# A change to a kernel

A Trainium2 kernel in Tile. Each change is traced through the code before it is run; then its result is given, and at the end why.

## The reference

~~~python
import jax, jax.numpy as jnp
from jax import lax
import numpy as np
D_MODEL = 1024
BATCH = 1
SEQ = 1024
DEPTH = 1
GRID_W = 64
N_HEADS = 8
HEAD_DIM = 64
ATTN_WIDTH = N_HEADS * HEAD_DIM
CONV_WIDTH = D_MODEL // 2
CONV_K = 3
WIN_ROWS_MAX = 8
WIN_COLS = 16
Q_COL_BLOCK = 16
KEY_COL_SPAN = 32
D_FF = 4 * D_MODEL
EPS = 1e-6
NEG_INF = -1e30
PROJ_SPLITS = [ATTN_WIDTH, ATTN_WIDTH, ATTN_WIDTH, CONV_WIDTH, CONV_WIDTH, CONV_WIDTH, D_MODEL]
PROJ_WIDTH = 3 * ATTN_WIDTH + 3 * CONV_WIDTH + 2 * D_MODEL
kernel_name = "hybrid_natten2d_shortconv_gated_encoder"
def rms_norm(x, g):
    xf = x.astype(jnp.float32)
    xf = xf * lax.rsqrt(jnp.mean(xf * xf, axis=-1, keepdims=True) + EPS)
    return xf.astype(x.dtype) * g
def _na_indices(rows):
    kr = min(WIN_ROWS_MAX, rows)
    r = np.arange(rows)
    row_start = np.clip(r - kr // 2, 0, rows - kr)
    key_rows = row_start[:, None] + np.arange(kr)[None, :]
    rel_r = key_rows - r[:, None] + WIN_ROWS_MAX - 1
    ncb = GRID_W // Q_COL_BLOCK
    j = np.arange(ncb)
    cb_start = np.clip(j * Q_COL_BLOCK - WIN_COLS // 2, 0, GRID_W - KEY_COL_SPAN)
    key_cols = cb_start[:, None] + np.arange(KEY_COL_SPAN)[None, :]
    q_cols = j[:, None] * Q_COL_BLOCK + np.arange(Q_COL_BLOCK)[None, :]
    win_start = np.clip(q_cols - WIN_COLS // 2, 0, GRID_W - WIN_COLS)
    kc = key_cols[:, None, :]
    col_mask = (kc >= win_start[..., None]) & (kc < win_start[..., None] + WIN_COLS)
    rel_c = np.clip(kc - q_cols[..., None] + WIN_COLS - 1, 0, 2 * WIN_COLS - 2)
    key_tok = key_rows[:, None, :, None] * GRID_W + key_cols[None, :, None, :]
    key_tok = key_tok.reshape(rows, ncb, kr * KEY_COL_SPAN).astype(np.int32)
    mask = np.broadcast_to(col_mask[:, :, None, :], (ncb, Q_COL_BLOCK, kr, KEY_COL_SPAN))
    mask = mask.reshape(ncb, Q_COL_BLOCK, kr * KEY_COL_SPAN)
    return kr, key_tok, rel_r.astype(np.int32), rel_c.astype(np.int32), mask
def neighbourhood_attention(q, k, v, rpb):
    B, S, H, dh = q.shape
    rows = S // GRID_W
    kr, key_tok, rel_r, rel_c, mask = _na_indices(rows)
    ncb = GRID_W // Q_COL_BLOCK
    qb = q.reshape(B, rows, ncb, Q_COL_BLOCK, H, dh)
    kb = k[:, key_tok]
    vb = v[:, key_tok]
    s = jnp.einsum('brjqhd,brjkhd->bhrjqk', qb, kb).astype(jnp.float32) * (dh ** -0.5)
    bias = rpb[:, rel_r[:, None, None, :, None], rel_c[None, :, :, None, :]]
    bias = bias.reshape(H, rows, ncb, Q_COL_BLOCK, kr * KEY_COL_SPAN).astype(jnp.float32)
    s = jnp.where(jnp.asarray(mask), s + bias[None], NEG_INF)
    p = jax.nn.softmax(s, axis=-1).astype(v.dtype)
    o = jnp.einsum('bhrjqk,brjkhd->brjqhd', p, vb)
    return o.reshape(B, S, H * dh)
def short_gated_conv(cb, cc, ch, w):
    z = cc * ch
    zp = jnp.pad(z, ((0, 0), (1, 1), (0, 0)))
    conv = zp[:, :-2] * w[0] + zp[:, 1:-1] * w[1] + zp[:, 2:] * w[2]
    return cb * conv
def setup_inputs(seed: int = 0) -> dict:
    key = jax.random.key(seed)
    ks = jax.random.split(key, 16)
    f32 = jnp.float32
    def nrm(k, shape, scale):
        return jax.random.normal(k, shape, f32) * scale
    return {
        "x": nrm(ks[0], (BATCH, SEQ, D_MODEL), 1.0),
        "norm1_g": 1.0 + nrm(ks[1], (DEPTH, D_MODEL), 0.02),
        "w_in": nrm(ks[2], (DEPTH, D_MODEL, PROJ_WIDTH), D_MODEL ** -0.5),
        "q_norm_g": 1.0 + nrm(ks[3], (DEPTH, HEAD_DIM), 0.02),
        "k_norm_g": 1.0 + nrm(ks[4], (DEPTH, HEAD_DIM), 0.02),
        "rpb": nrm(ks[5], (DEPTH, N_HEADS, 2 * WIN_ROWS_MAX - 1, 2 * WIN_COLS - 1), 0.5),
        "conv_w": nrm(ks[6], (DEPTH, CONV_K, CONV_WIDTH), CONV_K ** -0.5),
        "w_attn_branch": nrm(ks[7], (DEPTH, ATTN_WIDTH, D_MODEL), ATTN_WIDTH ** -0.5),
        "w_conv_branch": nrm(ks[8], (DEPTH, CONV_WIDTH, D_MODEL), CONV_WIDTH ** -0.5),
        "w_o": nrm(ks[9], (DEPTH, D_MODEL, D_MODEL), D_MODEL ** -0.5),
        "norm2_g": 1.0 + nrm(ks[10], (DEPTH, D_MODEL), 0.02),
        "w_mlp_in": nrm(ks[11], (DEPTH, D_MODEL, D_FF), D_MODEL ** -0.5),
        "w_mlp_out": nrm(ks[12], (DEPTH, D_FF, D_MODEL), D_FF ** -0.5),
    }
def reference(x, norm1_g, w_in, q_norm_g, k_norm_g, rpb, conv_w, w_attn_branch,
              w_conv_branch, w_o, norm2_g, w_mlp_in, w_mlp_out):
    B, S, _ = x.shape
    split_pts = [int(p) for p in np.cumsum(PROJ_SPLITS)]
    for l in range(DEPTH):
        u = rms_norm(x, norm1_g[l])
        proj = u @ w_in[l]
        q, k, v, cb, cc, ch, ga, gb = jnp.split(proj, split_pts, axis=-1)
        q = rms_norm(q.reshape(B, S, N_HEADS, HEAD_DIM), q_norm_g[l])
        k = rms_norm(k.reshape(B, S, N_HEADS, HEAD_DIM), k_norm_g[l])
        v = v.reshape(B, S, N_HEADS, HEAD_DIM)
        y_a = neighbourhood_attention(q, k, v, rpb[l]) @ w_attn_branch[l]
        y_b = short_gated_conv(cb, cc, ch, conv_w[l]) @ w_conv_branch[l]
        merged = jax.nn.sigmoid(ga) * y_a + jax.nn.sigmoid(gb) * y_b
        x = x + merged @ w_o[l]
        h = rms_norm(x, norm2_g[l]) @ w_mlp_in[l]
        x = x + jnp.square(jax.nn.relu(h)) @ w_mlp_out[l]
    return x
_drawn_inputs = setup_inputs
def setup_inputs(seed=0):
    import zlib
    import numpy as np
    out = dict(_drawn_inputs(seed))
    spreads = {}
    factors = {'norm1_g': 2.842, 'q_norm_g': 22.906, 'k_norm_g': 28.354, 'norm2_g': 12.19, 'rpb': 34.065}
    for name, (base, spread) in spreads.items():
        noise = np.random.default_rng([zlib.crc32(name.encode()), seed]).standard_normal(out[name].shape)
        drawn = base * np.exp(spread * noise) if base else spread * noise
        out[name] = __import__('jax').numpy.asarray(drawn.astype(out[name].dtype))
    for name, factor in factors.items():
        out[name] = (out[name] * factor).astype(out[name].dtype)
    return out
~~~

## The kernel

This version passes the check below. Parts that the changes do not touch are left out, as marked.

~~~python
from contextlib import ExitStack
from itertools import islice
import numpy as np
import concourse.bass as bass
import concourse.tile as tile
from concourse import mybir
from concourse.bass_isa import ReduceOp
from concourse._compat import with_exitstack
F32 = mybir.dt.float32
F16 = mybir.dt.float16
BF16 = mybir.dt.bfloat16
I32 = mybir.dt.int32
AF = mybir.ActivationFunctionType
OP = mybir.AluOpType
AX = mybir.AxisListType.X
D = 1024
S = 1024
H = 8
HD = 64
FF = 4096
EPS = 1e-6
NEG = -1e30
EXP = 0x7F800000
def plan():
    def block(w, groups, per=2, tiles=8, first=0):
        return [(w, first + k, per, groups) for k in range(0, tiles, per)]
# ... lines 27 to 40 left out
def encoder_block(ctx: ExitStack, tc: tile.TileContext, x, weights, cols, gqk, g2, rel, masks, out):
    nc = tc.nc
    V, A, G, T, SP = nc.vector, nc.scalar, nc.gpsimd, nc.tensor, nc.sync
    base = ctx.enter_context(tc.tile_pool(name="base", bufs=1))
    rawp = ctx.enter_context(tc.tile_pool(name="rawp", bufs=5))
    wsp = ctx.enter_context(tc.tile_pool(name="wsp", bufs=2))
    dram = ctx.enter_context(tc.tile_pool(name="dram", bufs=1, space=bass.MemoryType.DRAM))
    psum = ctx.enter_context(tc.tile_pool(name="psum", bufs=2, space=bass.MemoryType.PSUM))
    ctx.enter_context(tc.manual_schedule())
    banks = {"d": 3, "s": 3, "o": 2}
    def bank(tag):
        return psum.tile([128, 512], F32, name="ps_" + tag, tag=tag, bufs=banks[tag])
    def bank16(tag):
        return psum.tile([128, 1024], F16, name="ps16_" + tag, tag=tag, bufs=banks[tag])
    rc = [0]
    def anybank():
        rc[0] += 1
        return bank("dsodsods"[rc[0] % 8])
    sc = base.tile([128, 512], F32, name="sc")
    sci = sc.bitcast(I32)
    area = {"keep": [0, 0, 144], "prep": [144, 144, 240], "tmp": [240, 240, 512]}
    def cols_of(kind, n):
        a = area[kind]
        if a[1] + n > a[2]:
            assert kind != "keep"
            a[1] = a[0]
        a[1] += n
        return slice(a[1] - n, a[1])
    def keep(n=1):
        return cols_of("keep", n)
    def tmp(n=1):
        return cols_of("tmp", n)
    def at(c, i, n=1):
        return slice(c.start + i, c.start + i + n)
    def mul(a, b, out=None):
        out = out or tmp(a.stop - a.start)
        V.tensor_tensor(sc[:, out], sc[:, a], sc[:, b], op=OP.mult)
        return out
    def pow2(mx, top, s, inv, floor=True, more=0):
        if floor:
            V.tensor_scalar(sc[:, mx], sc[:, mx], 1e-30, None, op0=OP.max)
            yield
        V.tensor_scalar(sci[:, inv], sci[:, mx], EXP, None, op0=OP.bitwise_and)
        yield
        V.tensor_scalar(sci[:, s], sci[:, inv], -1.0, float((254 + top) << 23), op0=OP.mult, op1=OP.add)
        V.tensor_scalar(sci[:, inv], sci[:, inv], 1.0, float(-(top + more) * (1 << 23)), op0=OP.mult, op1=OP.add)
        yield
    fg, bg = [], []
    def advance(g):
        try:
            next(g)
            return True
        except StopIteration:
            return False
    def step(n=1):
        for _ in range(n):
            for g in list(fg):
                if not advance(g):
                    fg.remove(g)
    def tick(n=1):
        for _ in range(n):
            while bg and not advance(bg[0]):
                bg.pop(0)
    def drain():
        while fg:
            step()
    def flush():
        forced[0] = True
        while bg:
            tick()
            step()
        forced[0] = False
    late, units, forced = [], [0], [False]
    ones, turn = base.tile([128, 132], BF16, name="ones"), [0]
    V.memset(ones, 1.0)
    def ones_col():
        turn[0] = (turn[0] + 1) % 4
        return ones[:, 128 + turn[0]:129 + turn[0]]
    def all_sum(a, out, bk, floor):
        T.matmul(bk[:, 0:1], ones[:, 0:128], a, start=True, stop=True)
        yield
        V.tensor_scalar(sc[:, out], bk[:, 0:1], floor, None, op0=OP.max)
        yield
    def unit(mms, post=None, steps=0, ticks=0):
        for ps, l, r, a, b in mms:
            T.matmul(ps, l, r, start=a, stop=b)
        units[0] += 1
        settle()
        if post:
            late.append(post)
        for i in range(max(steps, ticks)):
            if i < steps:
                step()
            if i < ticks:
                tick()
    def settle():
        while late:
            late.pop(0)()
    wpool = {"ws": wsp}
    loads, loaded, done, vhome = [], [0], [0], []
    def load_into(t, ch, p):
        m = ch.widths[p][0] * ch.widths[p][1]
        SP.dma_start(t, bass.AP(tensor=weights.tensor, offset=weights.offset + ch.offs[p], ap=[[m, 128], [1, m]]))
    def load_upto(n):
        while loaded[0] < min(n, len(loads)):
            ch, p = loads[loaded[0]]
            loaded[0] += 1
            t = rawp.tile([128, 1024], F32, name="raw")
            load_into(t[:, :ch.widths[p][0] * ch.widths[p][1]], ch, p)
            ch.raw.append(t)
    class Chunk:
        def __init__(self, kind, widths, tag, rows, half, more):
            self.kind, self.bank = kind, {'Q': 'o', 'K': 's', 'C': 's'}.get(kind)
            self.tag, self.rows, self.widths, self.more = tag, rows, widths, more
            self.offs = []
            self.raw, self.ready, self.half, self.pool = [], more > 0, half, () if half is None else (1,)
        def prep(self):
            n = len(self.widths)
            nk = sum(k for k, _ in self.widths)
            rm, a, b, s = (cols_of("prep", i) for i in (nk, 1, 1, 1))
            self.inv = keep()
            tot = sum(k * w for k, w in self.widths)
            if self.kind in "QKCG":
                self.parts = wsp.tile([128, 2, tot], F16, name="w16_ws", tag="ws")
                for p, (k, w) in enumerate(self.widths):
                    A.activation(self.parts[:, 1, :k * w].bitcast(BF16), self.raw[p][:, :k * w], AF.Square,
                                 accum_out=sc[:, at(rm, p)])
                    yield
                V.tensor_reduce(sc[:, a], sc[:, at(rm, 0, n)], axis=AX, op=OP.add)
                c = ones_col()
                V.tensor_tensor(c, sc[:, a], sc[:, gm2], op=OP.mult)
                for _ in range(3):
                    yield
                yield from all_sum(c, b, bank(self.bank) if self.bank else anybank(), 1e-36)
                yield from pow2_half(b, 14, s, self.inv, more=self.more)
            else:
                yield from self.largest(rm, a, b)
                yield from pow2(b, 14, s, self.inv, self.kind != "V", more=self.more)
            V.tensor_scalar(sc[:, rm], sc[:, self.rows], sc[:, s], None, op0=OP.mult)
            yield
            if self.half is not None:
                if not self.half:
                    vhome.append(wsp.tile([128, 2, 2, tot], F16, name="w16_v", tag="ws"))
                self.parts = vhome[0][:, self.half]
            elif self.kind not in "QKCG":
                self.parts = wpool[self.tag].tile([128, 2, tot], F16, name="w16_" + self.tag, tag=self.tag)
            f = o = 0
            todo = []
            for p, (k, w) in enumerate(self.widths):
                todo.append((p, [(i * w, w, rm.start + o + i) for i in range(k)], f))
                f += k * w
                o += k
            prev, scaled = None, {}
            for it in todo + [None]:
                if prev:
                    p, parts, f = prev
                    for o, m, c in parts:
                        hi, lo = (self.parts[:, w, f + o:f + o + m] for w in range(2))
                        if p in self.pool:
                            G.tensor_tensor(lo, scaled[p][:, o:o + m], hi, op=OP.subtract)
                        else:
                            V.scalar_tensor_tensor(lo, self.raw[p][:, o:o + m], sc[:, c:c + 1], hi,
                                                   op0=OP.mult, op1=OP.subtract)
                    done[0] += 1
                    load_upto(done[0] + 5)
                if it:
                    p, parts, f = it
                    if p in self.pool:
                        scaled[p] = w1p.tile([128, 1024], F32, name="scaled", bufs=1)
                        for o, m, c in parts:
                            G.tensor_scalar(scaled[p][:, o:o + m], self.raw[p][:, o:o + m], sc[:, c:c + 1], 1.0,
                                            op0=OP.mult, op1=OP.mult)
                    for o, m, c in parts:
                        A.activation(self.parts[:, 0, f + o:f + o + m], self.raw[p][:, o:o + m], AF.Copy,
                                     scale=sc[:, c:c + 1])
                prev = it
                yield
        def largest(self, rm, a, b):
            o = 0
            for p, (k, w) in enumerate(self.widths):
                V.tensor_reduce(sc[:, at(rm, o, k)], self.raw[p][:, :k * w].rearrange("p (k w) -> p k w", k=k),
                                axis=AX, op=OP.max, apply_absolute_value=True)
                o += k
                yield
            while not self.ready:
                yield
            mul(rm, self.rows, rm)
            yield
            V.tensor_reduce(sc[:, a], sc[:, rm], axis=AX, op=OP.max, apply_absolute_value=True)
            if self.kind == "V":
                c = ones_col()
                V.tensor_copy(c, sc[:, a])
                yield from all_sum(c, b, bank("o"), 1e-30)
            else:
                G.partition_all_reduce(sc[:, b], sc[:, a], 128, ReduceOp.max)
                yield
    def push(*chunks):
        for ch in chunks:
            bg.append(ch.prep())
    rowsA, rowsB, rowsM = keep(4), keep(4), keep(8)
    consts = keep(20)
    g1, gm2 = at(consts, 0, 8), keep()
    rows = {"A": lambda j: rowsA, "B": lambda j: rowsB, "O": lambda j: rowsM}
    chunks, offset = {}, 0
    for (kind, j), pieces in plan():
        ch = chunks[kind, j] = Chunk(kind, [(nk, sum(n for _, n in cs)) for _, _, nk, cs in pieces],
# ... lines 247 to 259 left out
    wqk = pqk.enter_context(tc.tile_pool(name="pqk", bufs=2, side="right"))
    w1p = pln.enter_context(tc.tile_pool(name="pln", bufs=2, side="right"))
    xt = base.tile([128, 8, D], F32, name="xt", tag="Q")
    u16 = base.tile([128, 4, 2, D], F16, name="u16", tag="K")
    def load_x(b):
        SP.dma_start(xt[:, b], x[b * 128:(b + 1) * 128, :])
    gq = wqk.tile([128, 2, HD], F32, name="gq", bufs=1)
    warm = tmp()
    V.memset(sc[:, warm], 1.0)
    A.activation(sc[:, warm], sc[:, warm], AF.Sqrt)
    load_x(0)
    SP.dma_start(sc[:, consts], cols)
    load_upto(2)
    load_x(1)
# ... lines 274 to 276 left out
    load_upto(5)
    SP.dma_start(gq.rearrange("p a d -> p (a d)"), bass.AP(tensor=gqk.tensor, offset=gqk.offset,
                                                           ap=[[0, 128], [1, 2 * HD]]))
    for b in range(4, 8):
        load_x(b)
    idi = w1p.tile([128, 128], I32, name="idi", bufs=1)
    ident = w1p.tile([128, 128], F16, name="ident", bufs=1)
    G.iota(idi, pattern=[[1, 128]], base=0, channel_multiplier=-1)
    V.tensor_scalar(ident, idi, 0.0, None, op0=OP.is_equal)
    UT = base.tile([128, 2, 8, S], F16, name="uT", tag="U")
    VT = base.tile([128, 8, 2, 512], F16, name="vT", tag="V")
    def gain(g, top, s, inv):
        m = tmp()
        V.tensor_reduce(sc[:, m], g, axis=AX, op=OP.max, apply_absolute_value=True)
        yield
        V.tensor_scalar(sc[:, m], sc[:, m], 2.0 ** -20, None, op0=OP.max)
        yield
        yield from pow2(m, top, s, inv, floor=False)
# ... lines 295 to 308 left out
    def pow2_half(ss, top, s, inv, more=0):
        V.tensor_scalar(sci[:, ss], sci[:, ss], EXP, None, op0=OP.bitwise_and)
        yield
        V.tensor_scalar(sci[:, ss], sci[:, ss], 1.0, float(1 << 23), op0=OP.mult, op1=OP.add)
        yield
        V.tensor_scalar(sci[:, ss], sci[:, ss], 1, EXP, op0=OP.logical_shift_right, op1=OP.bitwise_and)
        yield
        V.tensor_scalar(sci[:, s], sci[:, ss], -1.0, float((190 + top) << 23), op0=OP.mult, op1=OP.add)
        V.tensor_scalar(sci[:, inv], sci[:, ss], 1.0, float((64 - top - more) << 23), op0=OP.mult, op1=OP.add)
        yield
    def norm(xin, sq, u):
        ss, y = tmp(), tmp()
        A.activation(sq, xin, AF.Square, accum_out=sc[:, ss])
        yield
        yield from rstd(ss, D, y, 10)
        A.activation(u[:, 0], xin, AF.Copy, scale=sc[:, y])
        yield
        V.scalar_tensor_tensor(u[:, 1], xin, sc[:, y], u[:, 0], op0=OP.mult, op1=OP.subtract)
    def ln_trans(u16, b, dst):
        for s in range(2):
            pt = bank16("o")
            for k in range(8):
                T.transpose(pt[:, k * 128:(k + 1) * 128], u16[:, s, k * 128:(k + 1) * 128], ident)
            o = dst[:, s, :, b * 128:(b + 1) * 128]
            i = pt.rearrange("p (k t) -> p k t", k=8)
            if s == 0:
                A.activation(o, i, AF.Copy)
            else:
                V.tensor_copy(o, i)
    def ln_turn(u16, b, dst):
        SP.dma_start_transpose(dst[:, :, :, b * 128:(b + 1) * 128].rearrange("p s k t -> p (s k) t"),
                               u16.rearrange("p s k -> p (s k)"))
    PASSES = ((0, 0), (0, 1), (1, 0))
    def group(ps, pairs):
        return [(ps, l, r, i == 0, i == len(pairs) - 1) for i, (l, r) in enumerate(pairs)]
    def tok_mms(ps, act, b, ch, nk, w, c, n=512):
        return group(ps, [(act(sa, k)[:, b * 128:(b + 1) * 128], ch.parts[:, sw, k * w + c:k * w + c + n])
                          for k in range(nk) for sa, sw in PASSES])
    def ch_mms(ps, act, half, ch, nk, w, c):
        return group(ps, [(ch.parts[:, sw, k * w + c:k * w + c + 128], act(sa, k)[:, half * 512:half * 512 + 512])
                          for k in range(nk) for sw, sa in PASSES])
    actU = lambda s, k: UT[:, s, k]
    sgq, isgq = keep(), keep()
    sq = w1p.tile([128, D], F32, name="sq", bufs=1)
    ln = [norm(xt[:, b], sq, u16[:, b % 4]) for b in range(8)]
    def ln_step(b, n=1):
        for _ in range(n):
            advance(ln[b])
    def qk_gain():
        g = gq[:, 0]
        V.tensor_tensor(g, g, gq[:, 1], op=OP.mult)
        yield
        yield from gain(g, 11, sgq, isgq)
    def v_unit(b, j, steps, ticks):
        ps = bank("ds"[b % 2])
        n, c = (512, 0) if j is None else (256, 256 * j)
        def post():
            hi, lo = (VT[:, b, s, c:c + n] for s in range(2))
            A.activation(hi, ps[:, :n], AF.Copy, scale=2.0 ** -20)
            V.scalar_tensor_tensor(lo, ps[:, :n], 2.0 ** -20, hi, op0=OP.mult, op1=OP.subtract)
        w = vhome[0] if j is None else vhome[0][:, j]
        unit(group(ps[:, :n], [(UT[:, sa, k, b * 128:(b + 1) * 128], w[..., sw, k * 256:(k + 1) * 256])
                               for k in range(8) for sa, sw in PASSES]), post, steps, ticks)
# ... lines 372 to 400 left out
    for p in range(11):
# ... lines 402 to 408 left out
        for q in (p,) if p < 6 else (2 * p - 6, 2 * p - 5):
            c = q // 2 + 3
            if c < 8 and q % 2 == 0:
                ln_step(c, 2)
                ln_turn(u16[:, c % 4], c, UT)
# ... lines 414 to 418 left out
    QD = base.tile([128, 4, 2, 2, S], F16, name="qD", tag="Q")
    KD = base.tile([128, 8, S], F16, name="kD", tag="K")
    pln.close()
    base2 = ctx.enter_context(tc.tile_pool(name="base2", bufs=1))
    BT = base2.tile([128, 2, 4, S], F16, name="bT", tag="B")
    pbias = ExitStack()
    wbias = pbias.enter_context(tc.tile_pool(name="pbias", bufs=2))
    mk = wbias.tile([128, 2, 384], BF16, name="mk", bufs=1)
    SP.dma_start(mk, masks)
    cneg, cinv = keep(), keep()
    V.tensor_scalar(sc[:, cneg], sc[:, isgq], -(2.0 ** -15), None, op0=OP.mult)
    V.tensor_scalar(sc[:, cinv], sc[:, sgq], 2.0 ** 15, None, op0=OP.mult)
    def bias_load(p):
        t = wbias.tile([128, 2, 3, 128], F32, name="bias")
        SP.dma_start(t.rearrange("p e b k -> p (e b k)"), rel[p])
        m = wbias.tile([128, 2, 384], F32, name="biasm")
        return t, m
    def bias_make(t, m, e):
        te = t[:, e].rearrange("p b k -> p (b k)")
        V.scalar_tensor_tensor(te, te, sc[:, cinv], mk[:, 0], op0=OP.mult, op1=OP.add)
        G.tensor_tensor(m[:, e], te, mk[:, 1], op=OP.add)
    bias = {0: bias_load(0)}
    def qk_vec(ps, inv, kind, res):
        qs = wqk.tile([128, 512], F32, name="qs", bufs=2)
        sq = wqk.tile([128, 512], F32, name="sq", bufs=1)
# ... lines 444 to 459 left out
        t = wqk.tile([128, 8, 2, r, HD], F16, name=kind + "16")
        q4 = q3[:, :, None, :].to_broadcast([128, 8, r, HD])
        A.activation(t[:, :, 0], q4, AF.Copy)
        yield
        V.tensor_tensor(t[:, :, 1], q4, t[:, :, 0], op=OP.subtract)
        res.append(t)
    q16 = {}
    todo = [("q", b) for b in range(8)] + [("k", b) for b in range(8)]
    def finish_qk(n):
        kind, b = todo[n]
        while not q16[n]:
            step()
        dst = QD.rearrange("p a e w t -> p (a e w) t") if kind == "q" else KD
        SP.dma_start_transpose(dst[:, :, b * 128:(b + 1) * 128], q16.pop(n)[0].rearrange("p h w r d -> p (h w r d)"))
    for n, (kind, b) in enumerate(todo):
        ch = cQ if kind == "q" else cK
# ... lines 476 to 479 left out
        def post(ps=ps, kind=kind, n=n, ch=ch):
            fg.append(qk_vec(ps, ch.inv, kind, q16[n]))
# ... lines 482 to 490 left out
    def conv_start(j):
        ch = cConv[j]
        ch.cwj = cols_of("prep", 3)
        V.tensor_scalar(sc[:, ch.cwj], sc[:, at(consts, 8 + 3 * j, 3)], sc[:, ch.inv], None, op0=OP.mult)
    conv_start(0)
    first = [bank("o"), bank("o")]
    for half in range(2):
        unit(ch_mms(first[half], actU, half, cConv[0], 8, 384, 0), None, 8, 0)
        finish_qk(13 + half)
    while not q16[15]:
        step()
    settle()
# ... lines 503 to 507 left out
    w2p = p2.enter_context(tc.tile_pool(name="p2", bufs=2))
    def perm(t, half=None):
        v = t.rearrange("p (r b c) -> p b r c", r=16, b=8)
        return v if half is None else v[:, 4 * half:4 * half + 4]
    def conv_post(j, g, half, ps, d):
        ch = cConv[j]
        p3 = ps.rearrange("p (b r c) -> p b r c", b=4, r=16)
        if g == 0:
            if half == 0:
                d["z"] = w2p.tile([128, S + 2], F32, name="z", bufs=1)
# ... lines 518 to 521 left out
        if g == 1:
            zn = perm(d["z"][:, 1:S + 1], half)
            V.tensor_tensor(zn, p3, zn, op=OP.mult)
            if half == 1:
                d["cv"] = w2p.tile([128, S], F32, name="cv", bufs=1)
                conv_tail.append(conv_taps(ch, d))
            return
        while not d.get("taps"):
            yield
        cv = d["cv"]
        V.tensor_tensor(perm(cv, half), p3, perm(cv, half), op=OP.mult)
        if half == 1:
            conv_tail.append(conv_split(j, cv))
    def conv_taps(ch, d):
        z, cv, c = d["z"], d["cv"], ch.cwj
        A.activation(cv, z[:, 0:S], AF.Copy, scale=sc[:, at(c, 0)])
        yield
        yield
        V.scalar_tensor_tensor(cv, z[:, 1:S + 1], sc[:, at(c, 1)], cv, op0=OP.mult, op1=OP.add)
        yield
        G.tensor_scalar(z[:, 2:], z[:, 2:], sc[:, at(c, 2)], 1.0, op0=OP.mult, op1=OP.mult)
        yield
        G.tensor_tensor(cv, cv, z[:, 2:], op=OP.add)
        yield
        d["taps"] = True
    def conv_split(j, cv):
# ... lines 548 to 559 left out
        yield
        G.tensor_tensor(bl, perm(cv), bh, op=OP.subtract)
    def conv_mms(first):
        for j in range(4):
# ... lines 564 to 568 left out
            for g in range(3):
                for half in range(2):
                    if j == 0 and g == 0:
                        ps = first[half]
                    else:
# ... lines 574 to 577 left out
    def conv_step(n):
        conv_live.extend(conv_q)
        conv_q.clear()
        while conv_live and not advance(conv_live[0]):
            conv_live.pop(0)
        for _ in range(n):
            if conv_tail and not advance(conv_tail[0]):
                conv_tail.pop(0)
    steps = [(p, i, e) for p in range(4) for i in range(8) for e in range(2)]
    N = len(steps)
    st, obank = {}, {}
    def rng(i):
        lo, hi = max(i - 1, 0), min(i + 1, 7)
        return lo, hi - lo + 1
    def at_qk(s):
        p, i, e = steps[s]
        lo, nb = rng(i)
        ps = bank("s")
        for w in range(2):
            T.matmul(ps[:, :nb * 128], QD[:, p, e, w, i * 128:(i + 1) * 128],
                     KD[:, 2 * p + e, lo * 128:(lo + nb) * 128], start=w == 0, stop=w == 1)
        st[s] = {"ps": ps, "n": nb * 128}
    def at_max(s):
        p, i, e = steps[s]
        d = st[s]
        t, m = bias[p]
        if 0 < i < 7:
            bm = m[:, e]
        else:
            bm = (t[:, e, 1:3] if i == 0 else t[:, e, 0:2]).rearrange("p b k -> p (b k)")
        z = d["z"] = w2p.tile([128, 384], F32, name="sz", bufs=5)
        d["mx"] = tmp()
        V.tensor_tensor_reduce(z[:, :d["n"]], d["ps"][:, :d["n"]], bm, sc[:, cneg], 3.0e38, OP.add, OP.min,
                               accum_out=sc[:, d["mx"]])
    def at_exp(s):
        d = st[s]
        if s % 2 == 0:
            d["sums"] = tmp(2)
        d["sm"] = at(st[s - s % 2]["sums"], s % 2)
        z = d["z"][:, :d["n"]]
        A.activation(z, z, AF.Exp, scale=-1.0, bias=sc[:, d["mx"]], accum_out=sc[:, d["sm"]])
    def at_recip(s):
        r = tmp(2)
        V.reciprocal(sc[:, r], sc[:, st[s]["sums"]])
        V.tensor_scalar(sc[:, r], sc[:, r], 2.0 ** 14, None, op0=OP.mult)
        st[s]["r"], st[s + 1]["r"] = at(r, 0), at(r, 1)
    def at_hi(s):
        d = st[s]
        n, e = d["n"], s % 2
        P = d["P"] = w2p.tile([128, 1536], F16, name="P16") if e == 0 else st[s - 1]["P"]
        d["hi"], d["lo"] = (P[:, (2 * e + w) * n:(2 * e + w + 1) * n] for w in range(2))
        A.activation(d["hi"], d["z"][:, :n], AF.Copy, scale=sc[:, d["r"]])
    def at_lo(s):
        d = st[s]
        V.scalar_tensor_tensor(d["lo"], d["z"][:, :d["n"]], sc[:, d["r"]], d["hi"], op0=OP.mult, op1=OP.subtract)
    def at_turn(s):
        d = st[s]
        PT = d["PT"] = w2p.tile([128, 12, 128], F16, name="PT")
        SP.dma_start_transpose(PT[:, :4 * d["n"] // 128], d["P"][:, :4 * d["n"]])
    def at_pv(s):
        p, i, _ = steps[s]
        lo, nb = rng(i)
        if i % 4 == 0:
            obank[p] = bank("o")
        O = obank[p]
        seq = [(k, sp, sv) for k in range(nb) for sp, sv in PASSES]
        for n, (k, sp, sv) in enumerate(seq):
            for e in range(2):
                hd = (2 * p + e) * HD
                T.matmul(O[64 * e:64 * e + 64, (i % 4) * 128:(i % 4 + 1) * 128],
                         VT[:, lo + k, sv, hd:hd + HD], st[s]["PT"][:, (2 * e + sp) * nb + k],
                         start=n == 0, stop=n == len(seq) - 1)
        for e in range(2):
            del st[s + e]
    def at_out(s):
        p, i, _ = steps[s]
        if i % 4 == 3:
            O = obank[p]
            half = slice((i // 4) * 512, (i // 4 + 1) * 512)
            hi, lo_ = QD[:, p, 0, 0, half], QD[:, p, 0, 1, half]
            A.activation(hi, O, AF.Copy, scale=2.0 ** -14)
            V.scalar_tensor_tensor(lo_, O, 2.0 ** -14, hi, op0=OP.mult, op1=OP.subtract)
    conv = conv_mms(first)
    def emit(n):
        for ps, l, r, a, b in islice(conv, n):
            T.matmul(ps, l, r, start=a, stop=b)
    for k in range(N + 11):
        p, w = k // 16, k % 16
        if p < 3 and w == 3:
            bias[p + 1] = bias_load(p + 1)
        if p < 3 and w in (9, 11):
            bias_make(*bias[p + 1], (w - 9) // 2)
        ok = lambda d: 0 <= k - d < N
        if ok(0):
            at_qk(k)
        emit(4)
        if ok(1):
            at_max(k - 1)
        if ok(4):
            at_hi(k - 4)
        if k % 2 and ok(3):
            at_recip(k - 3)
        if ok(5):
            at_lo(k - 5)
        if k % 2 == 0 and ok(6):
            at_turn(k - 6)
        if ok(1):
            at_exp(k - 1)
        conv_step(1)
        tick(1)
        emit(4 if k % 4 == 0 else 3)
        if k % 2 == 1 and ok(9):
            at_pv(k - 9)
        if k % 2 == 0 and ok(10):
            at_out(k - 10)
    emit(1000)
    while conv_live or conv_tail or conv_q:
        conv_step(1)
    flush()
    for k in range(4):
        V.tensor_scalar(sc[:, at(rowsA, k)], sc[:, cV[k // 2].inv], 2.0 ** 20, None, op0=OP.mult)
    for ch in cA + cB:
        ch.ready = True
    p2.close()
    pbias.close()
    p3 = ExitStack()
    wpool["wa"] = wpool["wb"] = p3.enter_context(tc.tile_pool(name="wab", bufs=2))
    w3p = p3.enter_context(tc.tile_pool(name="p3", bufs=2))
    M = (base.tile([128, 8, S], F16, name="mH", tag="K"), base.tile([128, 8, S], F16, name="mL", tag="V"))
    push(cA[0], cB[0])
    actA = lambda s, k: QD[:, k, 0, s]
    actB = lambda s, k: BT[:, s, k]
    def m_split(n, m, s):
        A.activation(M[0][:, n], m, AF.Copy, scale=sc[:, s])
        yield
        V.scalar_tensor_tensor(M[1][:, n], m, sc[:, s], M[0][:, n], op0=OP.mult, op1=OP.subtract)
    def m_done(n, m):
        mx, s = tmp(), tmp()
        V.tensor_reduce(sc[:, mx], m, axis=AX, op=OP.max, apply_absolute_value=True)
        yield
        yield from pow2(mx, 14, s, at(rowsM, n))
        yield from m_split(n, m, s)
    def gate_units(n, sg, post):
        j, cc = n // 2, (n % 2) * 128
        for g in range(2):
            for half in range(2):
                ps = anybank()
                def fin(ps=ps, g=g, half=half):
                    t = sg[g, half] = w3p.tile([128, 512], F32, name=f"sg{g}")
                    A.activation(t, ps, AF.Sigmoid, scale=sc[:, cG[j].inv])
                    post(g, half, t)
                unit(ch_mms(ps, actU, half, cG[j], 8, 512, 256 * g + cc), fin, 3, 3 if n < 7 else 6)
    def branch_units(n, post):
        j, cc = n // 2, (n % 2) * 128
        for g, act, ch in ((0, actA, cA[j]), (1, actB, cB[j])):
            for half in range(2):
                ps = anybank()
                unit(ch_mms(ps, act, half, ch, 4, 256, cc),
                     lambda ps=ps, g=g, half=half, ch=ch: post(g, half, ps, sc[:, ch.inv]), 2, 1)
    for n in range(8):
        j = n // 2
        if n % 2 == 0:
            if n:
                flush()
        if n % 2 == 0 and 0 < n < 6 or n == 1:
            push(cG[j + 1], cA[j + 1], cB[j + 1])
        sg, y, mt = {}, {}, []
        def add(half, t, sg=sg, mt=mt):
            if not mt:
                mt.append(w3p.tile([128, S], F32, name="m", bufs=1))
            m = mt[0]
            V.tensor_tensor(m[:, half * 512:half * 512 + 512], sg[0, half], t, op=OP.add)
        if n < 7:
            gate_units(n, sg, lambda g, half, t: None)
            if n == 0:
                flush()
            def post(g, half, ps, iv, sg=sg, add=add):
                t = sg[g, half]
                V.scalar_tensor_tensor(t, ps, iv, t, op0=OP.mult, op1=OP.mult)
                if g == 1:
                    add(half, t)
            branch_units(n, post)
            late.append(lambda n=n, mt=mt: fg.append(m_done(n, mt[0])))
        else:
# ... lines 762 to 764 left out
            def post(g, half, ps, iv, y=y):
                y[g, half] = w3p.tile([128, 512], F32, name=f"y{g}")
                A.activation(y[g, half], ps, AF.Copy, scale=iv)
            branch_units(n, post)
            X1 = base.tile([128, 8, D], F32, name="x1", tag="Q")
            for b in range(8):
                SP.dma_start(X1[:, b], x[b * 128:(b + 1) * 128, :])
            settle()
            drain()
# ... lines 774 to 788 left out
            def post7(g, half, t, add=add):
                V.tensor_tensor(t, t, y[g, half], op=OP.mult)
                if g == 1:
                    add(half, t)
# ... lines 793 to 799 left out
    w4p = p4.enter_context(tc.tile_pool(name="p4", bufs=2))
    g2b = w4p.tile([128, D], F32, name="g2b", bufs=1)
    SP.dma_start(g2b, bass.AP(tensor=g2.tensor, offset=g2.offset, ap=[[0, 128], [1, D]]))
    U2 = (base.tile([128, 4, 2, 4, 512], F16, name="u2T", tag="U"),
          w4p.tile([128, 3, 2, 4, 512], F16, name="u2x", bufs=1))
    HS = [dram.tile([128, 7, 4, 512], F32, name=f"hs{s}") for s in range(4)]
    actM = lambda s, k: M[s][:, k]
    actU2 = lambda f, s, k: U2[f // 4][:, f % 4, s, k]
    def sums(f, sub):
        z = [f[:, i] for i in range(7)]
        for o, a, b, op in ((5, 0, 2, OP.subtract), (2, 2, 3, OP.subtract), (4, 2, 0, OP.subtract), (6, 1, 4, OP.add)):
            sub.tensor_tensor(z[o], z[a], z[b], op=op)
            yield
    sg2, isg2 = keep(), keep()
    def g2_scale():
        yield from gain(g2b, 0, sg2, isg2)
        A.activation(g2b, g2b, AF.Copy, scale=sc[:, sg2])
    pair_done, fv = [0], []
    def pair(n):
# ... lines 819 to 823 left out
        yield from rstd(ss, D, y, 7)
        while pair_done[0] < n:
            yield
        if not n or n == 3:
            fv.append(((base if n else w4p).tile([128, 7, 512], F32, name="form", tag="V" if n else "as"),
                       (wsp if n else w4p).tile([128, 7, 2, 512], F16, name="v16", tag="ws" if n else "as")))
# ... lines 830 to 835 left out
        for a, b in ((0, 4), (4, 7)):
            A.activation(v[:, a:b, 0], f[:, a:b], AF.Copy)
            yield
            V.tensor_tensor(v[:, a:b, 1], f[:, a:b], v[:, a:b, 0], op=OP.subtract)
            yield
            SP.dma_start_transpose(U2[a // 4][:, :, :, :, 128 * n:128 * n + 128]
                                   .rearrange("p f s k t -> p (f s k) t"), v[:, a:b].rearrange("p f s k -> p (f s k)"))
        pair_done[0] = n + 1
    pe_done, ready = [-2], set()
    TAGS = ((base2, "B"), (base, "K"), (base, "V"))
    tsum = {}
    def gate(i):
        while pe_done[0] < i - 2 or (i == 2 and pair_done[0] < 4):
            yield
    def need(i):
        while i not in ready:
            assert bg
            forced[0] = True
            tick()
            step()
        forced[0] = False
    def sum_of(sm):
        b, a = cols_of("prep", 1), ones_col()
        V.tensor_reduce(sc[:, b], sc[:, sm], axis=AX, op=OP.add)
        V.tensor_copy(a, sc[:, b])
        return a, units[0]
    def scale_of(am, more):
        a, mark = am
        while units[0] < mark + 3 and not forced[0]:
            yield
        b, s, inv = cols_of("prep", 1), cols_of("prep", 1), keep()
        yield from all_sum(a, b, anybank(), 1e-36)
        yield from pow2_half(b, 14, s, inv, more)
        return s, inv
    P1 = {}
    def sums1(q):
        ch = c1[q]
        while q == 2 and pair_done[0] < 4:
            yield
        if q == 0:
            tsum[0] = w4p.tile([128, 1, 4, 512], F32, name="tsum", tag="as")[:, 0]
        elif q == 1 or q % 2 == 0:
            t = wsp.tile([128, 2, 4, 512], F32, name="tsum", tag="ws")
# ... lines 879 to 892 left out
    def prep1(q):
# ... lines 894 to 898 left out
        yield
        pool, tag = TAGS[q % 3]
        P = P1[q] = pool.tile([128, 7, 2, 512], F16, name="w16_1", tag=tag)
        view = lambda a, b, w: P[:, a:b, w]
        todo = [(0, 1, r[0][:, 0:1]), (1, 3, r[1]), (3, 5, t[:, 0:2]), (5, 7, t[:, 2:4])]
        prev = None
        for it in todo + [None]:
            if prev:
                a, b, w = prev
                V.scalar_tensor_tensor(view(a, b, 1), w, sc[:, s], view(a, b, 0), op0=OP.mult, op1=OP.subtract)
                if a == 1:
                    done[0] += 2
# ... lines 911 to 921 left out
    def proj(b, half, post=None):
        ps = anybank()
        def fin():
            o = X1[:, b, 512 * half:512 * half + 512]
            V.scalar_tensor_tensor(o, ps, sc[:, cO[half].inv], o, op0=OP.mult, op1=OP.add)
            if post:
                post()
        unit(tok_mms(ps, actM, b, cO[half], 8, 512, 0), fin, 6, 3)
    def wait(n):
        for _ in range(n):
            yield
    bg.extend([sums1(0), wait(6), prep1(0)])
    for b in range(8):
        proj(b, 0)
# ... lines 936 to 946 left out
    def h_done(q):
# ... lines 948 to 953 left out
        yield from sums(f, G)
        SP.dma_start(HS[q // 4][:, :, q % 4], f)
        live.remove(q)
        if q % 4 == 3:
# ... lines 958 to 962 left out
    def quad(q, c0=0, c1=512):
        need(q)
        if c0 == 0:
            while q - 2 in live:
                step()
            live.add(q)
            AS[q] = w4p.tile([128, 7, 512], F32, name="as", tag="as")
        ps = {}
        z = [AS[q][:, i, c0:c1] for i in range(7)]
        P = P1[q]
        def prod(i, f, w):
            ps[i] = anybank()[:, c0:c1]
            return group(ps[i], [(P[:, w, sw, k * 128:k * 128 + 128], actU2(f, sa, k)[:, c0:c1])
                                 for k in range(4) for sw, sa in PASSES])
        def post5():
            A.activation(z[3], ps[5], AF.Copy)
            V.tensor_tensor(z[1], z[3], z[5], op=OP.subtract)
        def post7():
            V.tensor_tensor(z[6], ps[7], z[5], op=OP.add)
            V.tensor_tensor(z[2], ps[4], z[6], op=OP.add)
            V.tensor_tensor(z[3], z[3], z[6], op=OP.subtract)
        def post3():
            V.tensor_tensor(z[1], ps[3], z[1], op=OP.add)
            if c1 == 512:
                fg.append(h_done(q))
        for i, f, w, post in (
                (1, 0, 0, lambda: A.activation(z[4], ps[1], AF.Copy)),
                (6, 4, 5, lambda: V.tensor_tensor(z[5], ps[6], z[4], op=OP.add)),
                (5, 2, 3, post5),
                (4, 3, 6, None),
                (2, 1, 1, lambda: V.tensor_tensor(z[0], ps[2], z[4], op=OP.add)),
                (7, 5, 4, post7),
                (3, 6, 2, post3)):
            unit(prod(i, f, w), post, 2, 5)
    def whole(q):
        quad(q)
        pe_done[0] = q + 1
    while pair_done[0] < 3:
        step()
    quad(0, 0, 256)
    quad(1, 0, 256)
    while pair_done[0] < 4:
        step()
    quad(0, 256, 512)
    pe_done[0] = 1
    quad(1, 256, 512)
    pe_done[0] = 2
    for q in range(2, 14):
        whole(q)
    OPS, X2 = {}, {}
    later = {}
    def w2x_load(s):
        pool = later["pool"] if s == 1 else wsp
        X2[s] = pool.tile([128, 4, 1024], F32, name="w2x", tag="w2x" if s == 1 else "ws", bufs=1 if s == 1 else 2)
        for i in range(4):
            load_into(X2[s][:, i], c2x[s], i)
    def h_load(n):
        s, f = n // 7, ORDER[n % 7][0]
        later["h", n] = later["hf"][:, n % 4]
        SP.dma_start(later["h", n], HS[s][:, f])
    ORDER = ((0, "w11"), (4, "t2"), (1, "w21"), (5, "t3"), (2, "t1"), (3, "t4"), (6, "w22"))
    def prep2(s):
        raw, x2 = c2[s].raw, X2[s]
        w11, w12 = raw[0:2], raw[2:4]
        w21, w22 = [x2[:, i] for i in range(2)], [x2[:, i] for i in range(2, 4)]
        while not r_ready[s]:
            yield
        Rs, iR = R[s]
        sm = cols_of("prep", 6)
        j = later["junk"]
        for i in range(4):
            A.activation(j[:, :1024], raw[i], AF.Square, scale=sc[:, iR], accum_out=sc[:, at(sm, i)])
            yield
        for i in range(2):
            A.activation(j, x2[:, 2 * i:2 * i + 2].rearrange("p a c -> p (a c)"), AF.Square, scale=sc[:, iR],
                         accum_out=sc[:, at(sm, 4 + i)])
            yield
        sw, inv = yield from scale_of(sum_of(sm), 0)
        fw = keep()
        mul(iR, sw, fw)
        c2[s].inv = inv
        yield
        T2 = None
        for o, (f, name) in enumerate(ORDER):
            n = 7 * s + o
            i = 16 + n
            yield from gate(i)
            while ("h", n) not in later:
                yield
            pool, tag = TAGS[i % 3]
            P = OPS[i] = pool.tile([128, 2, 2, 2048], F16, name="ops", tag=tag)
            if n and n + 2 < 28:
                h_load(n + 2)
            hf = later.pop(("h", n)).rearrange("p k t -> p (k t)")
            A.activation(P[:, 1, 0], hf, AF.Copy, scale=sc[:, Rs])
            yield
            w = {"w11": w11, "t1": w11, "t3": w12, "w21": w21, "w22": w22}.get(name) or [T2[:, i] for i in range(2)]
            for i2 in range(2):
                A.activation(P[:, 0, 0, 1024 * i2:1024 * i2 + 1024], w[i2], AF.Copy, scale=sc[:, fw])
            V.scalar_tensor_tensor(P[:, 1, 1], hf, sc[:, Rs], P[:, 1, 0], op0=OP.mult, op1=OP.subtract)
            yield
            for i2 in range(2):
                sl = slice(1024 * i2, 1024 * i2 + 1024)
                V.scalar_tensor_tensor(P[:, 0, 1, sl], w[i2], sc[:, fw], P[:, 0, 0, sl], op0=OP.mult, op1=OP.subtract)
                yield
            ready.add(i)
            if name == "w11":
                T2 = later["t2"]()
                for i2 in range(2):
                    G.tensor_tensor(w11[i2], w11[i2], w12[i2], op=OP.add)
                    G.tensor_tensor(T2[:, i2], w11[i2], w22[i2], op=OP.add)
                    yield
            elif name == "t2":
                for i2 in range(2):
                    G.tensor_tensor(w12[i2], w12[i2], w22[i2], op=OP.add)
                yield
            elif name == "t3":
                for i2 in range(2):
                    G.tensor_tensor(T2[:, i2], T2[:, i2], w21[i2], op=OP.add)
                yield
            elif name == "t1":
                done[0] += 4
                load_upto(done[0] + 5)
                if s < 3:
                    w2x_load(s + 1)
                    bg.append(prep2(s + 1))
            yield
    def first2():
        h0 = wsp.tile([128, 2, 4, 512], F32, name="h0", tag="ws")
        w2x_load(0)
        later["h", 0] = h0[:, 0]
        SP.dma_start(h0[:, 0], HS[0][:, 0])
        later["t2"] = lambda: h0[:, 1].rearrange("p (a k) t -> p a (k t)", a=2)
        later["junk"] = g2b.bitcast(BF16)
        yield from wait(12)
    bg.append(first2())
    bg.append(prep2(0))
    whole(14)
    whole(15)
    later["hf"] = base.tile([128, 4, 4, 512], F32, name="hf", tag="U")
    h_load(1)
    h_load(2)
    settle()
    while live:
        step()
    p4.close()
    p5 = ExitStack()
    w5p = later["pool"] = p5.enter_context(tc.tile_pool(name="p5", bufs=1, reuse_waits="tile"))
    acc = {i: w5p.tile([128, 4, 512], F32, name=f"acc{i}") for i in (1, 6, 7)}
    t2 = w5p.tile([128, 2, 1024], F32, name="t2")
    later["t2"] = lambda: t2
    later["junk"] = w5p.tile([128, 2048], BF16, name="junk")
    combined = set()
    PLACE = {2: ((0, 0),), 4: ((4, 512), (0, 512)), 5: ((4, 0),), 6: ((0, 512),)}
    SUM = {0: 1, 1: 6, 3: 7}
    def combine(j, o):
        x11, x12, x21, x22 = X1[:, j, :512], X1[:, j, 512:], X1[:, j + 4, :512], X1[:, j + 4, 512:]
        a1, a6, a7 = (acc[i][:, j] for i in (1, 6, 7))
        if o == 0:
            G.tensor_tensor(x11, x11, a1, op=OP.add)
        elif o == 1:
            V.tensor_tensor(a6, a6, a1, op=OP.add)
            yield
            G.tensor_tensor(x12, x12, a6, op=OP.subtract)
        else:
            V.tensor_tensor(a7, a7, a6, op=OP.add)
            yield
            G.tensor_tensor(x22, x22, a7, op=OP.subtract)
            V.tensor_tensor(x21, x21, a7, op=OP.add)
        combined.add((j, o))
        yield
    for n in range(28):
        s, o = n // 7, n % 7
        need(16 + n)
        P = OPS.pop(16 + n)
        inv = c2[s].inv
        for j in range(4):
            bk = anybank()
            for c, m in ((0, 256), (256, 256)) if n == 27 and j == 3 else ((0, 512),):
                ps = bk[:, c:c + m]
                def post(ps=ps, j=j, o=o, s=s, c=c, m=m, inv=inv):
                    if o in SUM:
                        t = acc[SUM[o]][:, j]
                        if s == 0:
                            A.activation(t, ps, AF.Copy, scale=sc[:, inv])
                        else:
                            V.scalar_tensor_tensor(t, ps, sc[:, inv], t, op0=OP.mult, op1=OP.add)
                        if s == 3:
                            fg.append(combine(j, o))
                        return
                    before = {2: 0, 4: 3, 5: 3, 6: 1}[o]
                    while s == 3 and (j, before) not in combined:
                        step()
                    for b, d in PLACE[o]:
                        t = X1[:, b + j, d + c:d + c + m]
                        V.scalar_tensor_tensor(t, ps, sc[:, inv], t, op0=OP.mult, op1=OP.add)
                    if s == 3:
                        b, d = PLACE[o][0]
                        r = (b + j) * 128
                        SP.dma_start(out[r:r + 128, d + c:d + c + m], X1[:, b + j, d + c:d + c + m])
                unit(group(ps, [(P[:, 1, sa, 512 * k + 128 * j:512 * k + 128 * j + 128],
                                 P[:, 0, sw, 512 * k + c:512 * k + c + m]) for k in range(4) for sa, sw in PASSES]),
                     post, 2, 4)
        pe_done[0] = 17 + n
    settle()
    p5.close()
def _masks():
    r = np.arange(16)[:, None, None, None, None]
    c = np.arange(8)[None, :, None, None, None]
    bb = np.arange(3)[None, None, :, None, None]
    kr = np.arange(16)[None, None, None, :, None]
    kc = np.arange(8)[None, None, None, None, :]
    start = np.clip(r - 4, 0, 8)
    row = (kr >= start) & (kr < start + 8)
    rel = 8 * bb + kc - c
    colm = (rel >= 0) & (rel <= 15)
    full = (16, 8, 3, 16, 8)
    row, colm = (np.broadcast_to(a, full).reshape(128, 384) for a in (row, colm))
    return np.stack([np.where(a, 0.0, NEG) for a in (row, colm)], 1).astype(mybir.dt.np(mybir.dt.bfloat16))
def kernel(x, norm1_g, w_in, q_norm_g, k_norm_g, rpb, conv_w, w_attn_branch, w_conv_branch, w_o,
# ... lines 1183 to 1210 left out
    args = {k[3:]: nc.dram_tensor(k, v.shape, mybir.dt.from_np(v.dtype), kind="ExternalInput").ap()
            for k, v in arrays.items()}
    args["out"] = nc.dram_tensor("out_y", (S, D), F32, kind="ExternalOutput").ap()
# ... lines 1214 to 1219 left out
~~~

## The check

Each version is built for the chip and then run in the instruction-level simulator with its race detector on. The run must end, and the outputs must be finite and agree with the reference within bounds. A version can fail by a data race, a semaphore race, a deadlock, NaN or inf, wrong values, a read of memory that it has not written, or a refusal by the build. The simulator fills memory that was never written with NaN and refuses most reads of bytes that still belong to an earlier tile. Tile gives a tile its slot at its first write; tiles of one tag take their slots in the order in which the code first writes them, while other ready work may be reordered; a deadlock over slots is found when the kernel is built. The race detector takes semaphore waits and drains, with what follows from them, as order. Queue order serves between TensorE's matmuls and transposes, except in the row-tile case below; on another engine it does not order a compute instruction's write after an earlier compute instruction's read, whatever the distance. It also counts as data races, when nothing orders them, two engines on one PSUM bank and 32-partition quadrant, reads included; two matmuls from different row tiles of one tiling mode into one bank and quadrant; and two Pool instructions in which different Q7 cores both read or both write the same 16 partitions, the cores being counted from each operand's start partition. A wait on an engine's compute instruction covers its earlier compute instructions. Most reads of SBUF or PSUM bytes last written under another tensor's name are refused, padding included.

## Change 1, to the kernel above

~~~diff
--- before.py
+++ after.py
@@ -169,7 +169,8 @@
                 V.tensor_reduce(sc[:, a], sc[:, at(rm, 0, n)], axis=AX, op=OP.add)
                 c = ones_col()
                 V.tensor_tensor(c, sc[:, a], sc[:, gm2], op=OP.mult)
-                for _ in range(3):
+                mark = units[0]
+                while units[0] < mark + 3 and not forced[0]:
                     yield
                 yield from all_sum(c, b, bank(self.bank) if self.bank else anybank(), 1e-36)
                 yield from pow2_half(b, 14, s, self.inv, more=self.more)
@@ -683,6 +684,7 @@
             at_turn(k - 6)
         if ok(1):
             at_exp(k - 1)
+        units[0] += 1
         conv_step(1)
         tick(1)
         emit(4 if k % 4 == 0 else 3)
@@ -1047,19 +1049,23 @@
             n = 7 * s + o
             i = 16 + n
             yield from gate(i)
+            pool, tag = TAGS[i % 3]
+            P = OPS[i] = pool.tile([128, 2, 2, 2048], F16, name="ops", tag=tag)
+            if n == 1:
+                later["h", 1] = P[:, 0].rearrange("p w m -> p (w m)").bitcast(F32).rearrange("p (k t) -> p k t", k=4)
+                SP.dma_start(later["h", 1], HS[0][:, ORDER[1][0]])
+                yield from wait(8)
             while ("h", n) not in later:
                 yield
-            pool, tag = TAGS[i % 3]
-            P = OPS[i] = pool.tile([128, 2, 2, 2048], F16, name="ops", tag=tag)
-            if n and n + 2 < 28:
+            if 1 < n < 26:
                 h_load(n + 2)
             hf = later.pop(("h", n)).rearrange("p k t -> p (k t)")
             A.activation(P[:, 1, 0], hf, AF.Copy, scale=sc[:, Rs])
             yield
+            V.scalar_tensor_tensor(P[:, 1, 1], hf, sc[:, Rs], P[:, 1, 0], op0=OP.mult, op1=OP.subtract)
             w = {"w11": w11, "t1": w11, "t3": w12, "w21": w21, "w22": w22}.get(name) or [T2[:, i] for i in range(2)]
             for i2 in range(2):
                 A.activation(P[:, 0, 0, 1024 * i2:1024 * i2 + 1024], w[i2], AF.Copy, scale=sc[:, fw])
-            V.scalar_tensor_tensor(P[:, 1, 1], hf, sc[:, Rs], P[:, 1, 0], op0=OP.mult, op1=OP.subtract)
             yield
             for i2 in range(2):
                 sl = slice(1024 * i2, 1024 * i2 + 1024)
@@ -1100,11 +1106,11 @@
     whole(14)
     whole(15)
     later["hf"] = base.tile([128, 4, 4, 512], F32, name="hf", tag="U")
-    h_load(1)
     h_load(2)
     settle()
     while live:
         step()
+    h_load(3)
     p4.close()
     p5 = ExitStack()
     w5p = later["pool"] = p5.enter_context(tc.tile_pool(name="p5", bufs=1, reuse_waits="tile"))
~~~

### Trace

1. The diff, in order.
   - `Chunk.prep`, kinds Q, K, C, G: three fixed yields become a wait for `units[0]` to grow by 3, or for `forced[0]`. It sits between the write of column `c` and `all_sum`.
   - Attention loop: `units[0] += 1` per `k`.
   - `prep2`: `OPS[i]` is created before the wait for `("h", n)`. For n == 1 the half `P[:, 0]`, viewed as F32 [128, 4, 512], receives the DMA from `HS[0][:, 4]`. The `h_load` condition becomes `1 < n < 26`. The `P[:, 1, 1]` subtraction moves ahead of the weight casts.
   - Tail of phase 4: `h_load(1)` goes, and `h_load(3)` is added after the `live` loop.

2. Can the counter wait spin for ever? `units[0]` grows in `unit`, and `flush` and `need` set `forced[0] = True` before ticking. In attention, a mark taken at k = 20 is met at k = 23. The old loop yielded at 20, 21, 22 and continued at 23, so the pace there is identical. In the gate phase, `flush()` precedes every even n > 0, and n == 0 flushes before `branch_units`. The visible waits all end. The Q/K loop and `conv_mms` are partly left out, so any unforced wait there stays unseen.

3. Does the longer delay hurt `c` or the banks? `ones_col` rotates four columns, but only `bg[0]` advances, so no other chunk takes a column meanwhile. The bank is requested when `all_sum` is called, and its matmul is emitted in that same advance. Its reader `V.tensor_scalar(sc[:, out], bk[:, 0:1]...)` follows one yield later. No PSUM slot is held through the wait. The `prep` columns are taken before the wait, in unchanged order within a chunk.

4. Is the wait late enough to leave Q, K or C parts unwritten at use? In phases driven by `unit`, three units may hold more than three ticks, so preparation can slip. Phase 3 closes on `flush()`. For Q, K and C the lines that enforce readiness are left out; this is a residual risk without a printed failure.

5. Extent of the new view. `P` is [128, 2, 2, 2048] F16; `P[:, 0]` is 4096 elements, 8192 bytes, 2048 F32, or 4 × 512. `HS[0][:, ORDER[1][0]]` is [128, 4, 512] F32. Shapes and dtypes agree, and SP only copies. The view belongs to the same tile as `P`.

6. Is the slot free for that DMA? n = 1 gives i = 17, 17 % 3 = 2, tag "V". Its former holder is `P1[14]`. `gate(17)` needs `pe_done[0] >= 15`, set by `whole(14)` after all its matmuls are emitted. The DMA therefore waits only on instructions already emitted. For n = 3, i = 19, the gate needs 17, set after n = 0 has been consumed from tag "K". Every later trip, up to n = 27 (i = 43, `pe_done` 41 after n = 24), follows this rule. An early `tile()` call takes no slot before its first write.

7. Does the weight write destroy h before both reads? ACT reads `hf` into `P[:, 1, 0]`; V reads `hf` and `P[:, 1, 0]` into `P[:, 1, 1]`; only then does ACT write `P[:, 0, 0]`. V's subtraction waits for ACT's first read through `P[:, 1, 0]`, and ACT's overwrite waits for V's read. That also orders ACT's own read against its write without queue order.

8. What of the upper half, `P[:, 0, 1]`, which V read as h and V later overwrites? That V write reads `P[:, 0, 0, sl]`, produced by the ACT cast, which waited for V's first subtraction. The order closes through ACT. Without the moved subtraction, h would have been overwritten before its use.

9. Are all h tiles loaded once? n = 0 comes from `first2`, n = 1 from the new DMA, n = 2 and 3 from the main line, n = 4..27 from trips 2..25. `hf` slots: 2→2, 3→3, 4→0, 5→1, 6→2 at trip 4, after trip 2's reads were emitted. Could trip 2 call `h_load(4)` before `hf` exists? It waits for `("h", 2)`, which only the main line sets after creating `hf`. Trip 3 needs `pe_done` 17, after `h_load(3)`. `HS[0]` was written by the early quads, and its DRAM tile dependency orders the load.

10. Does n = 1 running during `whole(15)` upset other data? `T2` is bound at n = 0 to `h0[:, 1]`, and n = 1 reads it before n = 3 changes it. `prep1(15)` precedes `prep2(0)` in `bg`. `wait(8)` sits inside the generator, and `need` keeps ticking it. SP's wait on quad 14 holds back nothing quad 14 needs.

11. Weighing: no printed line yields a race, cycle or stale read. The riskiest new access is the DMA of h into `P[:, 0]` followed by weights in the same bytes; the moved `V.scalar_tensor_tensor(P[:, 1, 1], hf, ...)` closes it. What remains is pacing in left-out Q/K/C lines. The forecast is that the version will pass.

Verdict before the run: it passes the check (chance of passing: 80 in 100).

### Result

The version passed the check. It also gave the right result on a Trainium2 chip.

## Why change 1 passed

A near version produced NaN or inf:

~~~text
NonfiniteError: the PE array's copy of I-8416's weights has 11705 nonfinite elements, 71.441650390625%
~~~

From that version to this one:

~~~diff
--- before.py
+++ after.py
@@ -1063,8 +1063,8 @@
             A.activation(P[:, 1, 0], hf, AF.Copy, scale=sc[:, Rs])
             yield
+            V.scalar_tensor_tensor(P[:, 1, 1], hf, sc[:, Rs], P[:, 1, 0], op0=OP.mult, op1=OP.subtract)
             w = {"w11": w11, "t1": w11, "t3": w12, "w21": w21, "w22": w22}.get(name) or [T2[:, i] for i in range(2)]
             for i2 in range(2):
                 A.activation(P[:, 0, 0, 1024 * i2:1024 * i2 + 1024], w[i2], AF.Copy, scale=sc[:, fw])
-            V.scalar_tensor_tensor(P[:, 1, 1], hf, sc[:, Rs], P[:, 1, 0], op0=OP.mult, op1=OP.subtract)
             yield
             for i2 in range(2):
~~~

The easiest place to break is trip n == 1 of `prep2`. There `later["h", 1]` is a view of `P[:, 0]`, so h and the future weight operand share 8192 bytes per partition. `P[:, 0, 0]` covers the first 4096 bytes, which are k = 0 and 1 of h.

The moved `V.scalar_tensor_tensor(P[:, 1, 1], hf, ...)` reads all of h before either cast into `P[:, 0, 0]`. The dependency on `P[:, 1, 0]` also puts ACT's first read of h before those casts. The later writes to `P[:, 0, 1]` read the casts' output, so they come last.

The near version cast first. Half of `hf` was then pairs of F16 weights read as F32, and the same half of the residual written to `P[:, 1, 1]` was garbage. `P[:, 1, sa, ...]` is the stationary operand, and the message speaks of the PE array's copy of the weights: 11705 of 128 × 128 = 16384 elements is 71.44 %. The message names only I-8416, not the tile, but the two versions differ in this one line's place alone, and only at n == 1 does `hf` share bytes with `P[:, 0]`.

The deciding rule comes from the code: tracked dependencies keep the written order, and that order must finish reading aliased bytes first. In the earlier passing kernel `hf` lay outside `P`, so the late subtraction was harmless.

The trace in hindsight. Step 7 decided it, with step 8 covering the upper half; step 8 also names the very failure of the near version. The recount agrees: 4096 F16 elements are 2048 F32; i = 17 takes tag "V" after `P1[14]`; i = 43 needs `pe_done` 41, set after n = 24; trips 2 to 25 load tiles 4 to 27.

Step 4 left the Q, K and C pacing open on left-out lines, and step 2 did so for the Q/K loop and `conv_mms`; the simulator and chip runs settle these for this version. Step 10's "`prep1(15)` precedes `prep2(0)` in `bg`" also rests on left-out lines, since only `prep1(0)` is printed being queued.

To carry over. When a change loads an input into bytes of the tile that will later hold a result, list every read of that input and check that each stands before the first write into those bytes, including reads on another engine that formerly came late without harm.
